# A change to a kernel

A Trainium2 kernel in Tile. Each change is traced through the code before it is run; then its result is given, and at the end why.

## The inputs

From the reference program:

~~~python
D_MODEL = 2048
BATCH = 1
SEQ = 512
DEPTH = 1
MEM_LEN = 256
EPS = 1e-6
NEG = -1e30
BIG = 1e30
NSA_HEADS = 8
NSA_KV_HEADS = 2
NSA_GROUP = NSA_HEADS // NSA_KV_HEADS
NSA_DK = 128
NSA_DV = 128
CMP_LEN = 32
CMP_STRIDE = 16
CMP_HIDDEN = 256
SEL_BLOCK = 64
SEL_TOP = 16
WINDOW = 512
NSA_QBLOCK = 64
GLA_HEADS = 4
GLA_DK = 128
GLA_DV = 256
GLA_GATE_RANK = 16
GLA_GATE_NORM = 16.0
GLA_CHUNK = 64
D_MIX = NSA_HEADS * NSA_DV + GLA_HEADS * GLA_DV
MEM_HEADS = 4
MEM_DH = 128
D_FF = -(-8 * D_MODEL // (3 * 256)) * 256
IN_SIZES = (
    NSA_HEADS * NSA_DK,
    NSA_KV_HEADS * NSA_DK, NSA_KV_HEADS * NSA_DV,
    NSA_KV_HEADS * NSA_DK, NSA_KV_HEADS * NSA_DV,
    NSA_KV_HEADS * NSA_DK, NSA_KV_HEADS * NSA_DV,
    3 * NSA_HEADS,
    GLA_HEADS * GLA_DK, GLA_HEADS * GLA_DK,
    GLA_HEADS * GLA_DV,
    GLA_GATE_RANK,
    GLA_HEADS * GLA_DV,
)
D_IN = sum(IN_SIZES)
kernel_name = 'hymba_nsa_gla_alibi_memory_block'
~~~

The reference program's inputs, by name, type and shape:

~~~text
x: float32 [1, 512, 2048]
mem: float32 [1, 256, 2048]
g_mix: float32 [1, 2048]
w_in: float32 [1, 2048, 5672]
b_nsa_gate: float32 [1, 24]
g_q: float32 [1, 128]
g_kc: float32 [1, 128]
g_ks: float32 [1, 128]
g_kw: float32 [1, 128]
pe_k: float32 [1, 32, 128]
pe_v: float32 [1, 32, 128]
w_ck1: float32 [1, 4096, 256]
w_ck2: float32 [1, 256, 128]
w_cv1: float32 [1, 4096, 256]
w_cv2: float32 [1, 256, 128]
g_nsa_out: float32 [1, 128]
w_gk2: float32 [1, 16, 512]
b_gk: float32 [1, 512]
g_gla_out: float32 [1, 256]
w_out: float32 [1, 2048, 2048]
g_cross: float32 [1, 2048]
g_mem: float32 [1, 2048]
w_cq: float32 [1, 2048, 512]
w_ck: float32 [1, 2048, 512]
w_cv: float32 [1, 2048, 512]
g_cq: float32 [1, 128]
g_ck: float32 [1, 128]
w_co: float32 [1, 512, 2048]
g_ffn: float32 [1, 2048]
w_gu: float32 [1, 2048, 11264]
w_down: float32 [1, 5632, 2048]
~~~

## The kernel

This version passes the check below. Parts that the changes do not touch are left out, as marked.

~~~python
import math
from contextlib import ExitStack
import numpy as np
import concourse.bass as bass
import concourse.tile as tile
from concourse import mybir
from concourse._compat import with_exitstack
F32 = mybir.dt.float32
F32R = mybir.dt.float32r
U32 = mybir.dt.uint32
AF = mybir.ActivationFunctionType
OP = mybir.AluOpType
AX = mybir.AxisListType
T = 512
D = 2048
KT = D // 128
MEM = 256
NT = T // 128
D_FF = 5632
NF = D_FF // 128
KP = KT // 2
NB = D_FF // 512
AHEAD = 150
EVICT = 170
NK = NF // 2
NH = 8
GH = 4
GATE_NORM = 16.0
EPS = 1e-6
HEAD_SCALE = 128.0 ** -0.5
LEVELS = (64, 32, 16, 8, 4, 2, 1)
UM = {s: 128 + 128 * n for n, s in enumerate(LEVELS)}
POFF = (0, 128, 384, 768)
PTB = 1
MIX_ORDER = (0, 1, 4, 5, 2, 3, 8, 9, 10, 11, 12, 6, 13, 14, 15, 7)
IN_ORDER = (1, 2, 8, 3, 9, 4, 10, 5, 11, 6, 12, 7, 13)
TOFF = (0, 512, 896, 1152)
W_SUM, W_NORM, W_LEVEL = 3, 2, 2
LAG = 3
SUMS = ((80, 190, 16), (222, 268, 4), (298, 311, 2), (323, 388, 10))
LATE_SUMS = 12
SV = {}
# ... lines 43 to 48 left out
NSV = _n
@with_exitstack
def hybrid_block(ctx: ExitStack, tc: tile.TileContext, x_t, mem_t, sv, cmat, umask, w_a, w_r67, w_v, w_vg, w_v3,
                 w_vsw, w_gk2, w_c1, w_c2, w_out, w_cq, w_ck, w_cv, w_co, w_gu, w_down, y_t):
    nc = tc.nc
    V, S, G, PE = nc.vector, nc.scalar, nc.gpsimd, nc.tensor
    const = ctx.enter_context(tc.tile_pool(name="const", bufs=1))
    held = ExitStack()
    pool_b = held.enter_context(tc.tile_pool(name="sbb", bufs=1))
    first = ExitStack()
    pool = first.enter_context(tc.tile_pool(name="sba", bufs=1, side="right"))
    LATE = {"X", "P", "PH", "PL", "Q", "n", "e", "st", "ss", "sm", "mn", "cf"}
    dram = ctx.enter_context(tc.tile_pool(name="dram", bufs=8, space=bass.MemoryType.DRAM))
    psp = ctx.enter_context(tc.tile_pool(name="ps", bufs=1, space=bass.MemoryType.PSUM))
    def sb(shape, tag, bufs, dt=F32):
        return (pool_b if tag in LATE else pool).tile(shape, dt, name=tag, tag=tag, bufs=bufs)
    def small(tag, bufs):
        return sb([128, 32], tag, bufs)
    def triple(tag):
        return small(tag, 2)[:, :3 * NT].rearrange("p (a i) -> p a i", i=NT)
    for tag, n, bufs in (("wh", 1024, 3), ("wl", 1024, 3), ("w", 1024, 2)):
        sb([128, n], tag, bufs, F32 if tag == "w" else F32R)
    def bank(tag):
        return psp.tile([128, 512], F32, name=tag, tag=tag, bufs={"mm": 3, "s": 2, "t": 2, "o": 1}[tag])
    BUFS = {"X": 32, "KV": 12, "M": 4, "Q": 4, "st": 4, "e": 2, "q1": 2, "n": 3, "on": 3, "rs": 1, "ss": 1}
    def row(tag, dt=F32):
        return sb([128, 512], tag, BUFS[tag], dt)
    last_mm = [None]
    def mm(*args, **kw):
        last_mm[0] = PE.matmul(*args, **kw)
    class Flows:
        def __init__(self):
            self.now, self.live, self.marks = 0, [], []
        def start(self, gen):
            f = [0, gen]
            self.live.append(f)
            self.step(f)
        def step(self, f):
            try:
                f[0] = self.now + next(f[1])
            except StopIteration:
                self.live.remove(f)
        def tick(self):
            self.now += 1
            while self.marks and self.marks[0][0] <= self.now:
                self.marks.pop(0)[1]()
            for f in list(self.live):
                if f[0] <= self.now:
                    self.step(f)
        def until(self, ready):
            while not ready():
                self.tick()
        def drain(self):
            self.until(lambda: not self.live)
    flows = Flows()
    td = [dram.tile([128, 2048], F32, name="td", tag="td", bufs=NK) for kp in range(NK)]
    def add_quarters(j, accumulate):
        dst = [td[i % NK][:, 1024 * (i // NK):1024 * (i // NK) + 1024] for i in (j, j - NK)]
        def go():
            if accumulate:
                i = G.dma_start(dst[0], dst[1] if j >= NK else w_down[1, j], accum_op=OP.add, max_dma_last_dim=2048)
            else:
                i = G.dma_start(dst[0], w_down[0 if j >= NK else 3, j % NK])
            tc.add_manual_dep(i.ins, last_mm[0].ins.name,
                              mybir.DependencyInfo(mybir.DependencyClass.Sync, mybir.DependencyReason.DATA),
                              reason="in its turn")
        return go
# ... lines 116 to 118 left out
    def split(hi, lo, src, gain=None):
        if gain is None:
            return S.copy(hi, src), V.tensor_sub(lo, src, hi)
        return (S.activation(hi, src, AF.Copy, scale=gain),
                V.scalar_tensor_tensor(lo, src, gain, hi, op0=OP.mult, op1=OP.subtract))
    last_cast = [None]
    def split_row(src, gain=None, tag="X"):
        pair = row(tag, F32R), row(tag, F32R)
        last_cast[0] = split(*pair, src, gain)[0]
        return pair
    class Weights:
        def __init__(self, src, cols, cut=1024, ahead=400, raws=(), step=1024):
            self.src, self.cols, self.cut, self.step, self.raws, self.parts = src, cols, cut, step, raws, []
            self.done = False
            if ahead:
                with tc.high_priority(offset=ahead):
                    while len(self.parts) * cut < cols:
                        self.load()
# ... lines 137 to 149 left out
        def __call__(self, a, n):
            if a // self.cut == len(self.parts):
                self.load()
            hi, lo = self.parts[a // self.cut]
            c = a % self.cut
            return hi[:, c:c + n], lo[:, c:c + n]
    def mm3(ps, lhs, rhs, start, stop, again=False):
        mm(ps, lhs[0], rhs[0], start=start, stop=False, skip_group_check=again)
        mm(ps, lhs[0], rhs[1], start=False, stop=False, skip_group_check=again)
        mm(ps, lhs[1], rhs[0], start=False, stop=stop, skip_group_check=again)
    def part(pair, a, n):
        return pair[0][:, a:a + n], pair[1][:, a:a + n]
    held_vecs = const.tile([128, 192], F32, name="vecs")
    vecs = held_vecs[:, :NSV]
    ident = const.tile([128, 128], F32, name="ident")
    cm = pool.tile([128, 640], F32, name="cm")
    nc.sync.dma_start(vecs, sv)
    S.preload_act_table_set("natural_log_exp_and_others")
    ones_r = pool.tile([128, 128], F32R, name="ones_r")
    dist, cdist = cm[:, 0:512], cm[:, 512:640]
    def vec(name, i=0, p=slice(0, 128)):
        a = SV[name][0] + i
        return vecs[p, a:a + 1]
    eps, one = vec("eps"), vec("one")
    ones = pool.tile([128, 64], F32, name="ones")
# ... lines 175 to 185 left out
    def inv_rms(dst, src, n, tmp):
        S.activation(dst, src, AF.Ln, bias=eps, scale=1.0 / n)
        S.activation(dst, dst, AF.Exp, scale=-0.5)
        S.activation(tmp, dst, AF.Square)
        V.scalar_tensor_tensor(tmp, src, n * EPS, tmp, op0=OP.add, op1=OP.mult)
        V.tensor_scalar(tmp, tmp, -0.5 / n, 1.5, op0=OP.mult, op1=OP.add)
        V.tensor_mul(dst, dst, tmp)
    def column_sums(sq, cols=T, tag="n", ps="s", wait=1, ahead=0):
        hi, lo = row(tag, F32R)[:, :cols], row(tag, F32R)[:, :cols]
        with tc.high_priority(offset=ahead):
            split(hi, lo, sq)
        yield wait
        ps = bank(ps)[:, :cols]
        mm(ps, ones_r, hi, start=True, stop=False)
        mm(ps, ones_r, lo, start=False, stop=True)
        return ps
    def token_norm(ss, n, cols=T):
        rs = row("rs")[:, :cols]
        ps = yield from column_sums(ss, cols, ahead=200)
        inv_rms(rs, ps, n, row("n")[:, :cols])
        return rs
    def token_norm_col(ss, n, tiles, more=None):
        ps = bank("s")
        for i in range(tiles):
            mm(ps[:, i:i + 1], ss[:, 128 * i:128 * i + 128], one, start=True, stop=more is None)
            if more is not None:
                mm(ps[:, i:i + 1], more[:, 128 * i:128 * i + 128], one, start=False, stop=True)
        rc = const.tile([128, 8], F32, name="rc", tag="rc", bufs=4)[:, :tiles]
        inv_rms(rc, ps[:, :tiles], n, const.tile([128, 32], F32, name="rt", tag="rt", bufs=1)[:, :tiles])
        return rc
    def head_norm(ps, rs, gain, dst, cols=T):
# ... lines 217 to 221 left out
        sq = row("n")[:, :cols]
# ... lines 223 to 231 left out
    def wide(dt=F32):
        return sb([128, 544], "KS", 4, dt)
    def project(w, src, cols=T, m=128):
        ps = bank("mm")
        for kt in range(len(src)):
            mm3(ps[:m, :cols], w(m * kt, m), src[kt], start=kt == 0, stop=kt == len(src) - 1)
            if kt % (2 * T // cols) == 1:
                flows.tick()
        return ps[:m, :cols]
    def natural(src, lhs, cols, n, before=None, after=None, tags=("mm", "mm", "o", "mm"), fine=False):
        acc = [bank(tags[i]) for i in range(n)]
        for kq in range(4):
# ... lines 244 to 258 left out
    def natural_end(acc, a, b, r, dst):
        out = []
        for i, t in enumerate(acc):
            d = dst(i)
            out.append(d)
            if isinstance(d, tuple):
                split(*d, t[:, a:b], r[:, i:i + 1])
            else:
                S.activation(d, t[:, a:b], AF.Copy, scale=r[:, i:i + 1])
        return out
    def spill(t):
        d = dram.tile([128, 512], F32, name="spill")
        G.dma_start(d, t)
        return d
    xg = []
    ss = row("ss")
    first_x = []
    def load_x(kt):
        xr = row("st")
        with tc.high_priority(offset=0 if kt < 4 else 40 if kt < 8 else 100):
# ... lines 279 to 286 left out
        sq = row("n")
        with tc.high_priority(offset=200 if kt == KT - 1 else -20 if kt < 4 else 0):
            S.activation(sq, xr, AF.Square)
            V.tensor_add(ss, ss, sq)
    def x_ahead(kq):
        while kq and len(xg) < min(4 * kq + 4, KT):
            load_x(len(xg))
        if kq == 3:
            flows.start(x_norm())
    def x_lhs(kt, i):
        if kt == len(xg):
            load_x(kt)
        return part(xg[kt], 128 * i, 128)
    norm = {}
    def x_norm():
        norm["row"] = yield from token_norm(ss, D)
        norm["col"] = token_norm_col(ss, D, NT)
# ... lines 304 to 309 left out
    rc2 = small("rc2", 1)[:, :NT]
# ... lines 311 to 317 left out
    gates = pool.tile([128, NT, 24], F32, name="gates")
    def in_tile(n):
        return project(Weights(w_a[n], 2048), xg)
# ... lines 321 to 332 left out
        S.activation(gates, gates, AF.Exp, scale=-1.0)
        V.tensor_scalar(gates, gates, 1.0, None, op0=OP.add)
# ... lines 335 to 351 left out
    fold = pool.tile([128, 64], F32, name="fold")
# ... lines 353 to 355 left out
    def steps(t, *dims):
        return type(t)(t.tensor, t.offset, [t.ap[0], *dims])
    def block(j):
        a = 128 * (j // 2) if j % 2 else 256 + 128 * (j // 2)
        return slice(a, a + 128)
# ... lines 361 to 366 left out
        S.activation(t1, pz, AF.Abs, bias=b)
        S.activation(t1, t1, AF.Exp, scale=-1.0)
        S.activation(t1, t1, AF.Ln, bias=one)
        la = row("q1")
        V.tensor_scalar(la, pz, b, 0.0, op0=OP.add, op1=OP.min)
# ... lines 372 to 382 left out
        at = sb([128, 1280], "P", 2)
        G.memset(at[:, :512], 0.0)
        diag = at[:, :512].rearrange("p (j i) -> p j i", i=128)
        def place(s, ps):
            if s == 0:
                m = um[0][:, 0:128][:, None, :].to_broadcast([128, NT, 128])
                V.copy_predicated(diag, m, ps.rearrange("p (j i) -> p j i", i=128))
                return
            c = UM[s]
            k = 64 // s
            m = um[c // 512][:, c % 512:c % 512 + 128].rearrange("p (u n s) -> p u n s", u=2, s=s)
            V.copy_predicated(steps(at, (256 + s, 2), (128, 2), (2 * s, k), (1, s)),
                              m[:, :, None].to_broadcast([128, 2, 2, k, s]),
                              steps(ps, (s, 2), (128, 2), (2 * s, k), (1, s)))
        yield 1
        ps = bank("s")
# ... lines 399 to 402 left out
        def level(s, ex):
            def v(t):
                return t.rearrange("p (n t s) -> p n t s", t=2, s=s)
            V.tensor_mul(v(ex)[:, :, 0], v(k)[:, :, 0], v(ex)[:, :, 0])
            if s == 256:
                for a, b in ((256, 384), (384, 256)):
                    V.tensor_mul(ex[:, a:a + 128], q[:, b:b + 128], ex[:, a:a + 128])
            else:
                V.tensor_mul(v(ex)[:, :, 1], v(q)[:, :, 0 if s == 128 else 1], v(ex)[:, :, 1])
            return ex
# ... lines 413 to 461 left out
        before = None
# ... lines 463 to 489 left out
        sq, s1 = row("on"), row("on")
# ... lines 491 to 504 left out
        ps = in_tile(2 * h)
# ... lines 506 to 527 left out
    def compress_unit(acc, which, lu, halves):
        w = Weights(w_c1[which, lu], 2048)
        for l in range(8):
            c = 128 * (l % 4)
            hi, lo = w(256 * l, 256)
            both = (acc[:, :256], halves[l // 4][:, c:c + 128], hi)
            high = (acc[:64, :256], halves[l // 4][:, c:c + 64], lo)
            first, last = lu == 0 and l == 0, lu == 3 and l == 7
            for i, m in enumerate((both, high) if first else (high, both)):
                mm(*m, start=first and i == 0, stop=last and i == 1)
            if l % 4 == 3:
                flows.tick()
# ... lines 540 to 546 left out
        S.activation(h1, pre, AF.Exp, scale=-1.0)
        V.tensor_scalar(h1, h1, 1.0, None, op0=OP.add)
# ... lines 549 to 558 left out
    def short_rows(n):
        us = []
        for kv in range(2):
            ps = in_tile(n + kv)
            u = row("KV")
            V.tensor_mul(u, ps, rs)
            us.append(u)
        return us
# ... lines 567 to 569 left out
    vc = pool.tile([96, 256], F32R, name="vc")
    done = set()
    def finish(gen, name):
        yield from gen
        done.add(name)
# ... lines 575 to 612 left out
    def nsa_head(h, ps):
# ... lines 614 to 617 left out
        sq = row("n")
# ... lines 619 to 629 left out
        V.tensor_scalar(sl, sl, slope, None, op0=OP.mult)
# ... lines 631 to 637 left out
        def coefficients(b):
            V.reciprocal(cf[:, b, :], sm[:, b, :])
            V.tensor_mul(cf[:, b, :], cf[:, b, :], gates[:, :, 3 * h + b])
        pc, pc3 = sb([128, NT, 32], "pc", 1), sb([128, NT, 3, 32], "pc3", 1)
        def visible(i, s):
            V.scalar_tensor_tensor(pc[:, i], cdist[:, 32 * i:32 * i + 32], sl[:, i:i + 1], s, op0=OP.mult, op1=OP.add)
        def weigh_blocks():
            V.tensor_reduce(mn[:, 0, :], pc, axis=AX.X, op=OP.min)
            V.tensor_sub(pc, mn[:, 0, :][:, :, None].to_broadcast([128, NT, 32]), pc)
            V.tensor_mul(pc, pc, sc[:, :, None].to_broadcast([128, NT, 32]))
            S.activation(pc, pc, AF.Exp)
            V.reduce_sum(sm[:, 0, :], pc, axis=AX.X)
            coefficients(0)
            V.tensor_mul(pc3, pc[:, :, None, :].to_broadcast([128, NT, 3, 32]),
                         cf[:, 0, :][:, :, None, None].to_broadcast([128, NT, 3, 32]))
        ps_ = []
        def scale(b):
            coefficients(1 + b)
            for i in range(NT):
                n = 128 * (i + 1)
                pi = ps_[b][:, POFF[i]:POFF[i] + n]
                V.tensor_scalar(pi, pi, cf[:, 1 + b, i:i + 1], None, op0=OP.mult)
# ... lines 660 to 694 left out
        for b in range(2):
            pt = sb([128, 1280], "PH", PTB, F32R), sb([128, 1280], "PL", PTB, F32R)
            def turn(j):
                n = 128 * (NT - j)
                tp = bank("t")
                for i in range(j, NT):
                    PE.transpose(tp[:, 128 * (i - j):128 * (i - j) + 128],
                                 ps_[b][:, POFF[i] + 128 * j:POFF[i] + 128 * j + 128], ident)
                split(*part(pt, TOFF[j], n), tp[:, :n])
            def weigh(j):
                n = 128 * (NT - j)
                mm3(o[:, 128 * j:], part(vsw[j], 256 * b + 128 * kv, 128), part(pt, TOFF[j], n),
                    start=False, stop=b == 1 and j == NT - 1)
# ... lines 708 to 720 left out
        sq = row("on")
# ... lines 722 to 735 left out
    def swish_gate(m, ps):
        t = row("st")
        G.dma_start(t, mix[8 + m])
        r1, e = row("q1"), row("st")
        V.tensor_mul(r1, ps, rs)
        S.activation(e, r1, AF.Exp, scale=-1.0)
        S.activation(e, e, AF.Ln, bias=one)
        S.activation(e, e, AF.Exp, scale=-1.0)
        V.tensor_mul(r1, r1, e)
        V.tensor_mul(t, t, r1)
        mix[8 + m] = spill(t) if m < 6 else t
    for n in IN_ORDER:
        ps = in_tile(16 + n)
# ... lines 749 to 753 left out
    ps = [bank("mm") for _ in range(2)]
# ... lines 755 to 772 left out
    ss = row("ss")
    x1g, x1d = [], []
    mem = {"k": [], "v": []}
    def load_mem(kt, hi, lo, raw, squares):
        t = row(raw)
        (nc.sync if squares else G).dma_start(t, mem_t[:, MEM * kt:MEM * kt + 512])
# ... lines 779 to 785 left out
        sq = row("n" if kt else "rs")
        S.activation(sq, t, AF.Square)
        if kt:
            V.tensor_add(mem["ss"], mem["ss"], sq)
# ... lines 790 to 808 left out
    def mem_norm():
        s = mem["ss"][:, :MEM]
        V.tensor_add(s, s, mem["ss"][:, MEM:])
        yield 1
        mem["col"] = token_norm_col(s, D, 2)
# ... lines 814 to 817 left out
        ss, f, tmp = [small(t, 2)[:, :8] for t in ("sm", "mn", "cf")]
# ... lines 819 to 843 left out
    def project_keys():
        flows.start(mem_norm())
        acc_k = [bank("t"), bank("t")]
        for kq in range(4):
            w = Weights(w_ck[kq], 2048)
            for k in range(4):
                kt = 4 * kq + k
                for i in range(2):
                    mm3(acc_k[i], part(mem["k"][kt], 128 * i, 128), w(512 * k, 512), start=kt == 0, stop=kt == KT - 1)
                flows.tick()
        flows.start(mem_keys(acc_k))
# ... lines 855 to 862 left out
    for m in range(KT):
        ps = begun[m] if m < 2 else project(Weights(w_out[m], 2048), mixp)
        added = V.tensor_add(xs[m], ps, xs[m])
        if m % 2 == 0:
            x1d.append(dram.tile([128, 1024], F32, name="x1", tag="x1", bufs=KP))
# ... lines 868 to 881 left out
    def cross_norm(ss):
        yield 1
        r = token_norm_col(ss, D, NT)
        r2 = const.tile([128, 8], F32, name="rc", tag="rc", bufs=4)[:, :4]
        V.tensor_mul(r2, r, r)
        rc.extend((r, r2))
    flows.start(cross_norm(ss))
    oc = []
    def cross_head(h, ps, wait):
# ... lines 891 to 894 left out
        sq = row("n")
        S.activation(sq, ps, AF.Square)
        yield 3
        pn = bank("s")
        for i in range(NT):
            mm(pn[:, i:i + 1], sq[:, 128 * i:128 * i + 128], one, start=True, stop=True)
        cf = triple("cf")
        sc, tmp, v = cf[:, 0], cf[:, 1], cf[:, 2]
# ... lines 903 to 907 left out
        for a in range(2):
            yield 1
            s = bank("s")
            for i in range(2):
                mm3(s[:, MEM * i:MEM * i + MEM], part(q, 128 * (2 * a + i), 128), part(ckp, MEM * h, MEM),
                    start=True, stop=True)
            p = row("e")
            two = slice(2 * a, 2 * a + 2)
            V.tensor_reduce(mn[:, 0, two], s.rearrange("p (i n) -> p i n", i=2), axis=AX.X, op=OP.max, negate=True)
            V.tensor_mul(mn[:, 0, two], mn[:, 0, two], sc[:, two])
            for i in range(2):
                j = 2 * a + i
                S.activation(p[:, MEM * i:MEM * i + MEM], s[:, MEM * i:MEM * i + MEM], AF.Exp,
                             bias=mn[:, 0, j:j + 1], scale=sc[:, j:j + 1], accum_out=sm[:, 0, j:j + 1])
            V.reciprocal(mn[:, 1, two], sm[:, 0, two])
            for i in range(2):
                j = 2 * a + i
                pi = p[:, MEM * i:MEM * i + MEM]
                V.tensor_scalar(pi, pi, mn[:, 1, j:j + 1], None, op0=OP.mult)
            halves.append(p)
        yield 3
# ... lines 929 to 942 left out
    sb([128, 24], "pad", 1)
    first.close()
    pool1 = ctx.enter_context(tc.tile_pool(name="sb1", bufs=1, side="right", reuse_waits="tile"))
    BUFS2 = {"T2": 8, "raw": 3, "qh": 5, "ql": 4, "PA": 16, "PB": 16, "C": 8, "hT": 1}
    COLS2 = {"raw": 2048, "qh": 1024, "ql": 1024, "PB": 1280}
    def sb1(tag, dt=F32):
        return pool1.tile([128, COLS2.get(tag, 512)], dt, name=tag, tag=tag, bufs=BUFS2[tag])
    for tag in ("T2", "raw", "qh", "ql"):
        sb1(tag)
    pool1.tile([128, 24], F32, name="pad")
    done_split = [None]
    def split_cols(raw, a, n):
        hi, lo = sb1("qh", F32R), sb1("ql", F32R)
        done_split[0] = split(hi[:, :n], lo[:, :n], raw[:, a:a + n])
        return hi, lo
    def wide_weights(src, ahead, queue):
        with tc.high_priority(offset=ahead):
            raw = sb1("raw")
            w = []
            for a in (0, 1024):
                queue.dma_start(raw[:, a:a + 1024], src[:, a:a + 1024])
                w.append(split_cols(raw, a, 1024))
        return lambda a, n: part(w[a // 1024], a % 1024, n)
    def behind(splits, h, wait=0):
        with tc.issue_after(splits[0].ins), tc.issue_after(splits[1].ins):
            flows.start(cross_head(h, qs[h], wait))
    def mem_again(n):
        with tc.high_priority(offset=150):
            load_mem(2 * n, row("X", F32R), row("X", F32R), "st", False)
    ws = [wide_weights(w_cq[h], 400, G) for h in (2, 3)]
    behind(done_split[0], 0)
    behind(done_split[0], 1, 4)
    qs.append(project(ws[0], x1g))
    wv = []
    def value_weights(j):
        with tc.high_priority(offset=150):
            if j % 2 == 0:
                wv.append(sb1("raw"))
            raw, a = wv[j // 2], 1024 * (j % 2)
            nc.sync.dma_start(raw[:, a:a + 1024], w_cv[j // 2, :, a:a + 1024])
            return split_cols(raw, a, 1024)
    halves = [value_weights(0)]
    behind(done_split[0], 2, 3)
    qs.append(project(ws[1], x1g))
    mem_again(0)
    with tc.issue_after(mem["split"][0].ins), tc.issue_after(mem["split"][1].ins):
        halves.append(value_weights(1))
    behind(mem["split"], 3)
    acc_v = [bank("mm"), bank("mm")]
    for j in range(8):
# ... lines 993 to 996 left out
        order = [(k, i) for k in range(2) for i in range(2)]
        for k, i in order if j < 7 else sorted(order, key=lambda o: o[1]):
            kt = 2 * j + k
            mm3(acc_v[i], part(mem["v"][kt], 128 * i, 128), part(halves[j], 512 * k, 512),
                start=kt == 0, stop=kt == KT - 1)
        flows.tick()
        flows.tick()
    cv = natural_end(acc_v, 0, 512, mem["col"], lambda i: row("st"))
    def co_part(ps, w, m, hs):
        for h in hs:
            mm3(ps, part(w, 256 * h + 128 * (m % 2), 128), oc[h], start=h == 0, stop=h == 3)
    both_raw = {}
    def raw_pair(p):
        both_raw[p] = raw = sb1("raw")
        if p < KP:
            nc.sync.dma_start(raw[:, :1024], w_co[p])
        if 0 <= p - LAG < KP:
            nc.sync.dma_start(raw[:, 1024:1536], w_gu[0, p - LAG, :, 1536:2048])
            nc.sync.dma_start(raw[:, 1536:2048], w_gu[0, p - LAG, :, 0:512])
    def co_weights(p, ahead=60):
        with tc.high_priority(offset=ahead):
            raw_pair(p)
            return split_cols(both_raw[p], 0, 1024)
# ... lines 1020 to 1033 left out
    pool2 = ctx.enter_context(tc.tile_pool(name="sb2", bufs=1, reuse_waits="tile"))
    def sb2(tag, dt=F32):
        return pool2.tile([128, COLS2.get(tag, 512)], dt, name=tag, tag=tag, bufs=BUFS2[tag])
    for tag in ("C", "hT", "PA", "PB"):
        sb2(tag)
    x1 = []
    for g in x1d:
        if len(x1) < 8:
            for c in (0, 512):
                t = sb2("PA")
                G.dma_start(t, g[:, c:c + 512])
                x1.append(t)
        else:
            t = sb2("PB")
            G.dma_start(t[:, :1024], g)
            x1 += [t[:, c:c + 512] for c in (0, 512)]
    for m in range(4):
        co_part(ps4[m], ws[m // 2], m, (3,))
    ss, ssd = sb2("hT"), dram.tile([128, 512], F32, name="ss", tag="ss", bufs=1)
    combos, x2d = [], []
    def begin_combos(m, x):
        if m % 2 == 0:
            if m < KT - 2:
                t = sb2("PB")
                both = t[:, 0:512], t[:, 512:1024], t
            else:
                both = sb2("C"), sb2("C")
            combos.append(both)
        both = combos[-1]
        S.activation(both[m % 2], x, AF.Copy, scale=vec("g_ffn", m))
        if m % 2:
            first = sb2("PA", F32R), sb2("PA", F32R)
            combos[-1] = [first, None, both]
            if m < KT - 1:
                q = both[2][:, :1024].rearrange("p (a c) -> p a c", a=2)[:, :, :256]
                split(*[t.rearrange("p (a c) -> p a c", a=2) for t in first], q)
            else:
                for i in range(2):
                    split(*part(first, 256 * i, 256), both[i][:, :256])
    def form_sums(kp):
        both = combos[kp][2]
        a, b = [[t[:, 256 * i:256 * i + 256] for i in range(2)] for t in both[:2]]
        s1 = both[2][:, 1024:] if kp < KP - 1 else sb2("C")[:, :256]
        V.tensor_add(s1, a[1], b[1])
        V.tensor_sub(a[1], a[0], a[1])
        V.tensor_sub(a[0], s1, a[0])
        V.tensor_sub(b[0], b[0], a[0])
        rest = sb2("PB", F32R), sb2("PB", F32R)
        combos[kp][1] = rest
        if kp < KP - 1:
            split(*rest, both[2])
        else:
            split(*part(rest, 0, 512), both[0])
            split(*part(rest, 512, 512), both[1])
            split(*part(rest, 1024, 256), s1)
    def factor(kp, a, i):
        return part(combos[kp][a > 1], 256 * (0, 1, 3, 4, 0, 1, 2)[a] + 128 * i, 128)
    def add_tile(m):
        xr = x1[m]
        if m < 4:
            ps = ps4[m]
        else:
            ps = bank("mm")
            co_part(ps, ws[m // 2], m, range(4))
        V.tensor_add(xr, ps, xr)
        if m % 4 == 0:
            x2d.append(dram.tile([128, 2048], F32, name="x2", tag="x2", bufs=4))
        S.dma_start(x2d[-1][:, 512 * (m % 4):512 * (m % 4) + 512], xr)
        begin_combos(m, xr)
        sq = ss if m == 0 else sb2("C")
        S.activation(sq, xr, AF.Square)
        if m == 1:
            G.dma_start(ssd, sq)
        elif m:
            G.dma_start(ssd if m % 2 else ss, sq, accum_op=OP.add)
    kept = [None] * KP
    def weights_1(n, kp):
        raw = sb1("raw")
        nc.sync.dma_start(raw[:, :1536], w_gu[n, kp, :, 512:2048])
        V.tensor_sub(raw[:, 0:1024], raw[:, 0:1024], raw[:, 512:1536])
        a = split_cols(raw, 0, 1024)
        V.tensor_add(raw[:, 1536:2048], raw[:, 0:512], raw[:, 1024:1536])
        kept[kp] = sb1("T2")
        S.copy(kept[kp], raw[:, 1536:2048])
        b = split_cols(raw, 1024, 1024)
        return part(b, 512, 512), part(b, 0, 512), part(a, 0, 512), part(a, 512, 512)
    def weights_2(n, kp):
        raw = sb1("raw")
        nc.sync.dma_start(raw[:, :1024], w_gu[n, kp, :, 0:1024])
        V.tensor_sub(raw[:, 1024:1536], raw[:, 0:512], kept[kp])
        a = split_cols(raw, 0, 1024)
        b = split_cols(raw, 1024, 512)
        return part(a, 0, 512), part(b, 0, 512), part(a, 512, 512)
    def weights_a(kp):
        p = kp + LAG
        with tc.high_priority(offset=60):
            if p >= KP:
                if p not in both_raw:
                    both_raw[p] = raw = sb1("raw")
                    for i in range(2):
                        if kp + i < KP:
                            nc.sync.dma_start(raw[:, 1024 * i:1024 * i + 512], w_gu[0, kp + i, :, 1536:2048])
                            nc.sync.dma_start(raw[:, 1024 * i + 512:1024 * i + 1024], w_gu[0, kp + i, :, 0:512])
                            both_raw[p + i] = raw
                a = split_cols(both_raw[p], 1024 * ((p - KP) % 2), 1024)
            else:
                a = split_cols(both_raw[p], 1024, 1024)
        return part(a, 0, 512), part(a, 512, 512)
    splits_b = {}
    def weights_b(n, kp):
        raw = sb1("raw")
        nc.sync.dma_start(raw[:, :1536], w_gu[n, kp, :, 512:2048])
        V.tensor_sub(raw[:, 0:1024], raw[:, 0:1024], raw[:, 512:1536])
        a = split_cols(raw, 0, 1024)
        V.tensor_add(raw[:, 1536:2048], raw[:, 0:512], raw[:, 1024:1536])
        kept[kp] = sb1("T2")
        S.copy(kept[kp], raw[:, 1536:2048])
        b = split_cols(raw, 1536, 512)
        splits_b[kp] = done_split[0]
        return part(b, 0, 512), part(a, 0, 512), part(a, 512, 512)
    def weights_c(n, kp):
        raw = sb1("raw")
        nc.sync.dma_start(raw[:, :1024], w_gu[n, kp, :, 0:1024])
        V.tensor_sub(raw[:, 0:512], raw[:, 0:512], kept[kp])
        a = split_cols(raw, 0, 1024)
        return part(a, 0, 512), part(a, 512, 512)
    def product(banks, kp, a, w, start, stop, again):
        for i in range(2):
            mm3(banks[i], factor(kp, a, i), w, start=start, stop=stop, again=again)
    PHASE_1 = (4, 0, 5, 3)
    PHASE_2 = (1, 2, 6)
    def phase(load, banks, plan, middle, last, fresh, ahead, extra, fence=()):
        ws = {}
        def weights(kp):
            with tc.high_priority(offset=AHEAD if kp > 1 else ahead), ExitStack() as behind:
                if kp == 2:
                    for i in fence:
                        behind.enter_context(tc.issue_after(i.ins))
                ws[kp] = load(kp)
        for kp in range(2):
            weights(kp)
        for p, a in enumerate(plan):
            for kp in range(2):
                product(banks[p], kp, a, ws[kp][p], fresh and kp == 0, False, not fresh)
        for kp in range(2, KP):
            weights(kp)
            for p in last if kp == KP - 1 else middle:
                product(banks[p], kp, plan[p], ws[kp][p], False, kp == KP - 1, not fresh)
            for go in extra.get(kp, ()):
                go()
    GRP = [range(g, min(g + 2, NB)) for g in range(0, NB, 2)]
    hd = [dram.tile([128, 7 * 512 * len(g)], F32, name="h", tag=f"h{g[0]}", bufs=1) for g in GRP]
    def turn(hs, n, k, tag="s"):
        def go():
            ps = [bank(tag), bank(tag)]
            for f in range(2):
                c = 256 * k + 128 * f
                for i in range(NT):
                    PE.transpose(ps[f][:, 128 * i:128 * i + 128], hs[i][:, c:c + 128], ident)
            e, o, a, b = [sb1("T2") for _ in range(4)]
            S.copy(e, ps[0])
            S.copy(o, ps[1])
            x, y = slice(0, 256), slice(256, 512)
            V.tensor_sub(a[:, x], e[:, y], o[:, y])
            V.tensor_sub(b[:, x], e[:, x], e[:, y])
            V.tensor_sub(a[:, y], a[:, x], e[:, x])
            V.tensor_add(b[:, y], o[:, x], a[:, y])
            d = hd[n // 2].rearrange("q (p c) -> q p c", p=7)
            c = 512 * (n % 2) + 256 * k
            S.dma_start(d[:, 0, c:c + 256], e[:, x])
            for p, t in ((1, o), (3, a), (5, b)):
                S.dma_start(d[:, p:p + 2, c:c + 256], t.rearrange("q (p c) -> q p c", p=2))
        return go
    first_banks = [bank("t"), bank("t")], [bank("s"), bank("s")]
    def first_products(kp, w):
        for i, banks in enumerate(first_banks):
            product(banks, kp, i, w[i], kp == 0, kp == KP - 1, False)
    for p in range(KP):
        if 1 <= p < KP - 1:
            ws.append(co_weights(p + 1))
        if p >= LAG:
            w = weights_a(p - LAG)
        for m in (2 * p, 2 * p + 1):
            add_tile(m)
        if p >= LAG:
            first_products(p - LAG, w)
        if 0 < p < KP - 1:
            form_sums(p - 1)
    for kp in range(KP - LAG, KP):
        first_products(kp, weights_a(kp))
    tw = {(step, kp): dram.tile([128, 1024], F32, name="tw", tag="tw", bufs=8) for kp in range(4) for step in (1, 3)}
    def make_sum(step, kp, accumulate):
        def go():
            src = ((w_down[0, kp], w_down[1, kp]) if step == 1 else (w_down[2, kp], td[kp][:, 1024:]))[accumulate]
            if accumulate:
                i = G.dma_start(tw[step, kp], src, accum_op=OP.add, max_dma_last_dim=2048)
            else:
                i = G.dma_start(tw[step, kp], src)
            tc.add_manual_dep(i.ins, last_mm[0].ins.name,
                              mybir.DependencyInfo(mybir.DependencyClass.Sync, mybir.DependencyReason.DATA),
                              reason="in its turn")
        return go
    assert len(sums) == 2 * LATE_SUMS
    ready_made = sums + [make_sum(*k, accumulate) for k in tw for accumulate in range(2)]
    def two_sums():
        return {kp: [ready_made.pop(0)] for kp in (3, 7) if ready_made}
    rc2 = []
    gate = []
    hs = None
    fence = ()
    for n in range(NB):
        if n == 0:
            b1, bp = first_banks
            u, c11 = [sb2("C") for _ in range(2)], [sb2("C") for _ in range(2)]
            with tc.high_priority(offset=2 * EVICT):
                for i in range(2):
                    fa = S.copy(u[i], b1[i])
                for i in range(2):
                    fv = V.tensor_add(c11[i], u[i], bp[i])
            bu, b2, b3 = [bank("mm"), bank("mm")], [bank("mm"), bank("o")], [bank("t"), bank("t")]
            def last_sums():
                with tc.high_priority(offset=AHEAD):
                    for kp in (KP - 2, KP - 1):
                        with tc.issue_after(splits_b[kp - KP + 3][0].ins), tc.issue_after(splits_b[kp - KP + 3][1].ins):
                            form_sums(kp)
            phase(lambda kp: weights_b(n, kp), (bu, b2, b3), (4, 5, 3), (1, 2, 0), (0, 1, 2), True, 40,
                  {2: [last_sums]}, (fa, fv))
        else:
            b1 = c11 = [bank("mm"), bank("mm")]
            bu = [bank("s"), bank("s")]
            b2 = [bank("t"), bank("t")]
            b3 = [bank("mm"), bank("o")]
            phase(lambda kp: weights_1(n, kp), (bu, b1, b2, b3), PHASE_1, (2, 3, 1, 0), (1, 0, 2, 3), True, AHEAD, two_sums(),
                  fence)
            u = [sb2("C") for _ in range(2)]
        c22 = [sb2("C") for _ in range(2)]
        with tc.high_priority(offset=EVICT):
            for i in range(2):
                if n:
                    fa = S.copy(u[i], b1[i])
                V.tensor_add(u[i], u[i], bu[i])
            for i in range(2):
                V.tensor_add(c22[i], u[i], b2[i])
            for i in range(2):
                fv = V.tensor_add(c22[i], c22[i], b3[i])
        extra = {}
        if hs:
            extra = {2: [turn(hs, n - 1, 0)], 4: [turn(hs, n - 1, 1)], 6: [lambda: gate.append(last_mm[0])]}
            extra.update(two_sums())
        if n == 0:
            def scales():
                ss2 = sb2("C")
                G.dma_start(ss2, ssd)
                rc2.append(token_norm_col(ss, D, NT, ss2))
            phase(lambda kp: weights_c(n, kp), (b2, b3), (2, 6), (0, 1), (0, 1), False, AHEAD, {3: [scales]}, (fv,))
            rc2 = rc2[0]
        else:
            phase(lambda kp: weights_2(n, kp), (b1, b2, b3), PHASE_2, (1, 0, 2), (0, 1, 2), False, AHEAD, extra,
                  (fa, fv))
        g1, g2 = [sb2("C") for _ in range(2)], [sb2("C") for _ in range(2)]
        with tc.high_priority(offset=EVICT):
            for i in range(2):
                fa = S.activation(g1[i], c11[i], AF.Silu, scale=rc2[:, i:i + 1])
            for i in range(2):
                V.tensor_add(g2[i], u[i], b2[i])
            for i in range(2):
                fv = V.tensor_add(u[i], u[i], b3[i])
        fence = fa, fv
        for i in range(2):
            S.activation(g2[i], g2[i], AF.Silu, scale=rc2[:, 2 + i:3 + i])
        for i in range(2):
            V.scalar_tensor_tensor(g1[i], u[i], rc2[:, i:i + 1], g1[i], op0=OP.mult, op1=OP.mult)
        for i in range(2):
            V.scalar_tensor_tensor(g2[i], c22[i], rc2[:, 2 + i:3 + i], g2[i], op0=OP.mult, op1=OP.mult)
        hs = g1 + g2
    STEPS = ((6,), (0, 3), (4, 5), (1, 2))
    quad = [(i, j) for i in range(2) for j in range(2)]
    groups, dw = {}, {}
    SPLIT_AT = {(1, 3): (1, 6)}
    for s in (1, 2, 3):
        SPLIT_AT[s, 4], SPLIT_AT[s, 5] = (s, 10), (s, 14)
        if s > 1:
            SPLIT_AT[s, 0], SPLIT_AT[s, 1], SPLIT_AT[s, 2], SPLIT_AT[s, 3] = (s - 1, 18), (s, 2), (s, 4), (s, 6)
    h_raw = {}
    def split_h(step, g):
        n = 512 * len(GRP[g])
        for a in STEPS[step]:
            hi, lo = sb2("PB", F32R), sb2("PB", F32R)
            split(hi[:, :n], lo[:, :n], h_raw.pop((a, g))[:, :n])
            groups[a, g] = hi, lo
    def load_h(step, g):
        n = 512 * len(GRP[g])
        for a in STEPS[step]:
            raw = h_raw[a, g] = sb2("PB")
            i = G.dma_start(raw[:, :n], hd[g][:, a * n:a * n + n])
            if step == 0 and g in (2, 3):
                tc.add_manual_dep(i.ins, gate[-1].ins.name,
                                  mybir.DependencyInfo(mybir.DependencyClass.Sync, mybir.DependencyReason.DATA),
                                  reason="in its turn")
        if (step, g) not in SPLIT_AT:
            split_h(step, g)
    def late_splits(step, kp):
        for (s, g), at in SPLIT_AT.items():
            if at == (step, kp):
                with tc.issue_after(done_split[0][0].ins), tc.issue_after(done_split[0][1].ins):
                    split_h(s, g)
    def load_w(step, kp):
        with tc.high_priority(offset=AHEAD):
            raw = sb1("raw")
            x, y = raw[:, :1024], raw[:, 1024:]
            if step == 0:
                nc.sync.dma_start(x, w_down[3, kp])
                nc.sync.dma_start(y, w_down[3, kp + 1])
            elif step == 1:
                nc.sync.dma_start(x, w_down[0, kp])
                nc.sync.dma_start(y, tw.get((1, kp), w_down[1, kp]))
            elif step == 2:
                nc.sync.dma_start(raw, td[kp])
                x, y = y, x
# ... lines 1353 to 1365 left out
    def down_product(step, r, kp, which):
        a, c = STEPS[step][r], 256 * (kp % 4)
        fresh = (step, r) != (2, 0)
        for x in which:
            i, j = quad[x]
            mm3(banks[r][x], part(groups[a, kp // 4], c + 128 * i, 128), part(dw[step, kp][r], 512 * j, 512),
                start=fresh and kp == 0, stop=kp == NK - 1, again=not fresh)
    res = {}
    def turn_x2(m, raw):
        b, j = m // 8, m % 8 // 4
        if m % 8 == 0:
            res[1, b] = [sb1("T2") for _ in range(4)]
            if b:
                res[0, b] = [sb2("C") for _ in range(4)]
            else:
                res[0, b] = [sb2("PA") for _ in range(4)]
        ps = bank("t")
        for i in range(NT):
# ... lines 1384 to 1387 left out
    def store(x, a, b):
        i, j = quad[x]
        c = 1024 * b + 512 * j
        nc.sync.dma_start(y_t[2 * a + i, :, c:c + 512], res[a, b][x])
    def gather(op, a, b, src, x, last=False, halves=False):
        if halves:
            i, j = quad[x]
            for c, queue in ((0, nc.sync), (256, nc.scalar)):
                op(res[a, b][x][:, c:c + 256], res[a, b][x][:, c:c + 256], src[x][:, c:c + 256])
                n = 1024 * b + 512 * j + c
                queue.dma_start(y_t[2 * a + i, :, n:n + 256], res[a, b][x][:, c:c + 256])
            return
        op(res[a, b][x], res[a, b][x], src[x])
        if last:
            store(x, a, b)
    def gather_all(*steps):
        for s in steps:
            for x in range(4):
                gather(*s[:4], x, *s[4:])
    ADD, SUB = V.tensor_add, V.tensor_sub
    SETS = ("mm", "o", "t", "t"), ("s", "s", "mm", "mm")
# ... lines 1409 to 1411 left out
    for step, plan in enumerate(STEPS):
        rs_ = range(len(plan))
        if step == 0:
            banks[0] = banks[1]
        elif step == 1:
            banks = [[bank(t) for t in SETS[r]] for r in rs_]
        elif step == 2:
            banks[1] = [bank(t) for t in SETS[1]]
        else:
            banks = [[bank(t) for t in SETS[r]] for r in rs_]
        for kp in range(NK):
# ... lines 1423 to 1425 left out
            if kp in (1, NK - 1):
                for r in rs_ if kp == 1 or step == 2 else reversed(rs_):
                    for x in range(4):
                        for k in (kp - 1, kp):
                            down_product(step, r, k, (x,))
                        if step == 3 and kp == NK - 1:
                            gather(ADD, *((0, 0), (1, 0))[r], banks[r], x, True, (r, x) == (0, 3))
            elif 1 < kp < NK - 2:
                for r in rs_:
                    down_product(step, r, kp, range(4))
            if step == 0 and kp % 2 and 5 <= kp < 21:
                for m in (kp - 5, kp - 4):
                    if m % 4 == 0:
                        raw = sb1("raw")
                        nc.sync.dma_start(raw, x2d[m // 4])
                    turn_x2(m, raw)
            if step == 0 and kp in (2, 4):
                turn(hs, NB - 1, kp // 2 - 1, "t")()
            if step == 0 and kp in (5, 11):
                load_h(0, len(GRP) - (2 if kp == 5 else 1))
            if step < 3 and kp % 4 == 3:
                load_h(step + 1, kp // 4)
        if step < 3:
            load_h(step + 1, len(GRP) - 1)
        with tc.high_priority(offset=EVICT):
            if step == 0:
                gather_all((ADD, 0, 1, banks[0]))
            elif step == 1:
                gather_all((ADD, 0, 1, banks[1]), (ADD, 1, 1, banks[1]), (ADD, 0, 0, banks[0]))
            elif step == 2:
                u = [sb2("C") for x in range(4)]
                for x in range(4):
                    S.copy(u[x], banks[0][x])
# ... lines 1459 to 1461 left out
        if step == 2:
            for x in range(4):
                store(x, 0, 1)
            gather_all((SUB, 1, 1, u, True), (ADD, 1, 0, u))
_OUT = (4, 128, 2048)
def _a_tiles(w):
    k, n = w.shape
    return np.ascontiguousarray(w.reshape(k // 128, 128, n // 128, 128).transpose(2, 1, 0, 3)).reshape(
        n // 128, 128, k)
def _b_group(w):
    return np.ascontiguousarray(w.reshape(4, 4, 128, w.shape[1]).transpose(0, 2, 1, 3)).reshape(4, 128, -1)
# ... lines 1473 to 1501 left out
    tiles = []
# ... lines 1503 to 1512 left out
    def col(v):
        return v.reshape(-1, 128).T
    sv = np.zeros((128, NSV), f)
    def put(name, v):
        s = SV[name]
        sv[:, s[0]:s[1]] = v
# ... lines 1519 to 1528 left out
    def c1(w):
        return np.ascontiguousarray(w.reshape(4, 8, 128, 256).transpose(0, 2, 1, 3)).reshape(4, 128, 2048)
    def c2(w):
        return w.reshape(2, 128, 128).transpose(1, 0, 2)
# ... lines 1533 to 1552 left out
def kernel(**inputs):
    import concourse.bacc as bacc
    from concourse.bass_utils import run_bass_kernel_spmd
    arrays = _pack(inputs)
    nc = bacc.Bacc("TRN2", target_bir_lowering=False, num_devices=1)
    args = [nc.dram_tensor(k, v.shape, mybir.dt.from_np(v.dtype), kind="ExternalInput").ap()
            for k, v in arrays.items()]
    args.append(nc.dram_tensor("out_0_dram", _OUT, F32, kind="ExternalOutput").ap())
    with tile.TileContext(nc) as tc:
        hybrid_block(tc, *args)
    r = run_bass_kernel_spmd(nc, [arrays], core_ids=[0])
    return r.results[0]["out_0_dram"].reshape(1, T, D)
~~~

## The check

Each version is built for the chip and then run in the instruction-level simulator with its race detector on. The run must end, and the outputs must be finite and agree with the reference within bounds. A version can fail by a data race, a semaphore race, a deadlock, NaN or inf, wrong values, a read of memory that it has not written, or a refusal by the build. The simulator fills memory that was never written with NaN and refuses most reads of bytes that still belong to an earlier tile. Tile gives a tile its slot at its first write; tiles of one tag take their slots in the order in which the code first writes them, while other ready work may be reordered; a deadlock over slots is found when the kernel is built.

## Change 1, to the kernel above

~~~diff
--- before.py
+++ after.py
@@ -1100,12 +1100,26 @@
             x2d.append(dram.tile([128, 2048], F32, name="x2", tag="x2", bufs=4))
         S.dma_start(x2d[-1][:, 512 * (m % 4):512 * (m % 4) + 512], xr)
         begin_combos(m, xr)
-        sq = ss if m == 0 else sb2("C")
-        S.activation(sq, xr, AF.Square)
-        if m == 1:
-            G.dma_start(ssd, sq)
-        elif m:
-            G.dma_start(ssd if m % 2 else ss, sq, accum_op=OP.add)
+    squares = {}
+    def load_square(m, gate):
+        t = squares[m] = sb2("C") if m else ss
+        i = G.dma_start(t, x2d[m // 4][:, 512 * (m % 4):512 * (m % 4) + 512])
+        tc.add_manual_dep(i.ins, gate.ins.name,
+                          mybir.DependencyInfo(mybir.DependencyClass.Sync, mybir.DependencyReason.DATA),
+                          reason="in its turn")
+    def add_squares(now, then):
+        def go():
+            with tc.issue_after(done_split[0][0].ins):
+                for m in now:
+                    S.activation(squares[m], squares[m], AF.Square)
+            for m in now:
+                if m == 1:
+                    G.dma_start(ssd, squares[m])
+                elif m:
+                    G.dma_start(ssd if m % 2 else ss, squares[m], accum_op=OP.add)
+            for m in then:
+                load_square(m, last_mm[0])
+        return go
     kept = [None] * KP
     def weights_1(n, kp):
         raw = sb1("raw")
@@ -1221,6 +1235,13 @@
             form_sums(p - 1)
     for kp in range(KP - LAG, KP):
         first_products(kp, weights_a(kp))
+        if kp == KP - 3:
+            for m in range(5):
+                load_square(m, last_mm[0])
+        elif kp == KP - 2:
+            add_squares((0, 1, 2), ())()
+        else:
+            add_squares((3, 4), ())()
     tw = {(step, kp): dram.tile([128, 1024], F32, name="tw", tag="tw", bufs=8) for kp in range(4) for step in (1, 3)}
     def make_sum(step, kp, accumulate):
         def go():
@@ -1251,19 +1272,28 @@
                 for i in range(2):
                     fv = V.tensor_add(c11[i], u[i], bp[i])
             bu, b2, b3 = [bank("mm"), bank("mm")], [bank("mm"), bank("o")], [bank("t"), bank("t")]
+            with tc.issue_after(fv.ins):
+                for m in range(5, 9):
+                    load_square(m, last_mm[0])
             def last_sums():
                 with tc.high_priority(offset=AHEAD):
                     for kp in (KP - 2, KP - 1):
                         with tc.issue_after(splits_b[kp - KP + 3][0].ins), tc.issue_after(splits_b[kp - KP + 3][1].ins):
                             form_sums(kp)
             phase(lambda kp: weights_b(n, kp), (bu, b2, b3), (4, 5, 3), (1, 2, 0), (0, 1, 2), True, 40,
-                  {2: [last_sums]}, (fa, fv))
+                  {2: [last_sums, add_squares((5, 6), (9, 10))], 3: [add_squares((7, 8), (11, 12))],
+                   4: [add_squares((9, 10), (13, 14))], 5: [add_squares((11, 12), (15,))], 6: [add_squares((13, 14), ())],
+                   7: [add_squares((15,), ())]}, (fa, fv))
+            G.dma_start(ss, ssd, accum_op=OP.add)
         else:
             b1 = c11 = [bank("mm"), bank("mm")]
             bu = [bank("s"), bank("s")]
             b2 = [bank("t"), bank("t")]
             b3 = [bank("mm"), bank("o")]
-            phase(lambda kp: weights_1(n, kp), (bu, b1, b2, b3), PHASE_1, (2, 3, 1, 0), (1, 0, 2, 3), True, AHEAD, two_sums(),
+            extra = two_sums()
+            if n == 1:
+                extra[2] = [scales]
+            phase(lambda kp: weights_1(n, kp), (bu, b1, b2, b3), PHASE_1, (2, 3, 1, 0), (1, 0, 2, 3), True, AHEAD, extra,
                   fence)
             u = [sb2("C") for _ in range(2)]
         c22 = [sb2("C") for _ in range(2)]
@@ -1281,30 +1311,40 @@
             extra = {2: [turn(hs, n - 1, 0)], 4: [turn(hs, n - 1, 1)], 6: [lambda: gate.append(last_mm[0])]}
             extra.update(two_sums())
         if n == 0:
-            def scales():
-                ss2 = sb2("C")
-                G.dma_start(ss2, ssd)
-                rc2.append(token_norm_col(ss, D, NT, ss2))
-            phase(lambda kp: weights_c(n, kp), (b2, b3), (2, 6), (0, 1), (0, 1), False, AHEAD, {3: [scales]}, (fv,))
-            rc2 = rc2[0]
+            phase(lambda kp: weights_c(n, kp), (b2, b3), (2, 6), (0, 1), (0, 1), False, AHEAD,
+                  {}, (fv,))
         else:
             phase(lambda kp: weights_2(n, kp), (b1, b2, b3), PHASE_2, (1, 0, 2), (0, 1, 2), False, AHEAD, extra,
                   (fa, fv))
-        g1, g2 = [sb2("C") for _ in range(2)], [sb2("C") for _ in range(2)]
+        g1 = [sb2("C") for _ in range(2)] if n else c11
+        g2 = [sb2("C") for _ in range(2)]
         with tc.high_priority(offset=EVICT):
-            for i in range(2):
-                fa = S.activation(g1[i], c11[i], AF.Silu, scale=rc2[:, i:i + 1])
+            if n:
+                for i in range(2):
+                    fa = S.activation(g1[i], c11[i], AF.Silu, scale=rc2[0][:, i:i + 1])
             for i in range(2):
                 V.tensor_add(g2[i], u[i], b2[i])
             for i in range(2):
                 fv = V.tensor_add(u[i], u[i], b3[i])
-        fence = fa, fv
-        for i in range(2):
-            S.activation(g2[i], g2[i], AF.Silu, scale=rc2[:, 2 + i:3 + i])
-        for i in range(2):
-            V.scalar_tensor_tensor(g1[i], u[i], rc2[:, i:i + 1], g1[i], op0=OP.mult, op1=OP.mult)
-        for i in range(2):
-            V.scalar_tensor_tensor(g2[i], c22[i], rc2[:, 2 + i:3 + i], g2[i], op0=OP.mult, op1=OP.mult)
+        fence = (fa, fv) if n else (fv,)
+        def gates(u=u, c22=c22, g1=g1, g2=g2, first=n == 0):
+            r = rc2[0]
+            if first:
+                for i in range(2):
+                    S.activation(g1[i], g1[i], AF.Silu, scale=r[:, i:i + 1])
+            for i in range(2):
+                S.activation(g2[i], g2[i], AF.Silu, scale=r[:, 2 + i:3 + i])
+            for i in range(2):
+                V.scalar_tensor_tensor(g1[i], u[i], r[:, i:i + 1], g1[i], op0=OP.mult, op1=OP.mult)
+            for i in range(2):
+                V.scalar_tensor_tensor(g2[i], c22[i], r[:, 2 + i:3 + i], g2[i], op0=OP.mult, op1=OP.mult)
+        if n:
+            gates()
+        else:
+            def scales(gates=gates):
+                with tc.issue_after(last_mm[0].ins):
+                    rc2.append(token_norm_col(ss, D, NT))
+                gates()
         hs = g1 + g2
     STEPS = ((6,), (0, 3), (4, 5), (1, 2))
     quad = [(i, j) for i in range(2) for j in range(2)]
~~~

### Trace

1. The hunks in order.
 - `add_tile`: the inline Square and its accumulating DMAs are removed. `load_square` reloads a row of x2 from DRAM `x2d` into `ss` (tag hT) or a "C" tile, with a Sync edge to a matmul. `add_squares` squares in place, then adds into `ssd` (DRAM) or `ss` (SBUF).
 - First-products tail: loads 0..4, then squares 0..4, around kp = 5, 6, 7.
 - n == 0, first phase: loads 5..8 under `issue_after(fv.ins)`; extras at kp 2..7 handle 5..15; then `G.dma_start(ss, ssd, accum_op=OP.add)`.
 - n == 1, first phase: `extra[2] = [scales]`.
 - n == 0, second phase: the `{3: [scales]}` extra goes. `g1` becomes `c11`, and the Silu and product lines move into `gates`, run inside `scales`. Touched: tag C (8 slots), PSUM tag "s" (2 banks), `rc` and `rc2`.

2. Who writes the reloaded bytes? `S.dma_start(x2d[-1][:, 512 * (m % 4):...], xr)` for all m = 0..15 runs before the p loop ends. `load_square(m)` reads `x2d[m // 4][:, 512 * (m % 4):...]`: m = 0 gives tile 0, columns 0..511; m = 7 gives tile 1, columns 1536..2047; m = 15 gives tile 3, columns 1536..2047. The DRAM read depends on a tracked DRAM write. The source is written in full.

3. Do the sums cover each m once? Now-lists: (0,1,2), (3,4), (5,6), (7,8), (9,10), (11,12), (13,14), (15,). m = 0 is squared in `ss`; m = 1 starts `ssd`; odd m add to `ssd`, even m to `ss`. Each `then` list precedes its use: 9,10 are loaded at kp 2 and squared at kp 4; 15 is loaded at kp 5 and squared at kp 7. The last add brings `ssd` into `ss`, so `token_norm_col(ss, D, NT)` without `more` has the whole sum. All accumulates are issued from GpSimd, which the Trainium skill requires for accumulation in a DMA. Sum correct.

4. Does `issue_after(fv.ins)` around loads 5..8 order anything? `fv` is on the Vector engine and the loads are on gpsimd; the edge applies only to instructions on the engine of `fv`. It adds no edge, and no correctness rests on it, since the manual Sync dep names an earlier matmul.

5. C slots in the first phase of n = 0, in first-write order. C1, C2 are the pair of m = 14, 15 (live until `form_sums(7)`). C3..C6 are squares 1..4. C7, C8 are `u`; C9, C10 are `c11`, which reuse slots of finished squares. Squares 5..8 are C11..C14. With C1, C2, `u`, `c11` live (6), two slots remain: squares 5, 6 take them and 7, 8 wait for them. Squares 5, 6 finish after an ACT edge to the split of `weights_b(0, 2)`, which needs only raw, qh, ql, T2 slots. Then 7, 8 start.

6. Can `form_sums(7)` be starved? Its `s1` is `sb2("C")`, next in the order after square 8. It needs square 7 or 8 to finish: `add_squares((7, 8), (11, 12))` at kp 3, edged to the split of `weights_b(0, 3)`. That split does not need kp 7's factors; matmuls of kp 2 and 3 use combos 2 and 3. So `s1` gets a slot, C1, C2 and `s1` are released, and squares 9..15 pass through four slots. No cycle here.

7. C slots at the end of n = 0. `c22` takes 2, `g2` takes 2 through `V.tensor_add(g2[i], u[i], b2[i])`. Live: `u` 2, `c11` 2 (now also `g1`), `c22` 2, `g2` 2. That is 8 of 8. All are still read by the deferred `gates`: `u` and `c22` by the `scalar_tensor_tensor` lines, `g1` and `g2` there and later as `hs`. In the old code `u` and `c22` were released inside n = 0. Now nothing in C is released before `gates` has run. Question: what must happen before `gates` runs?

8. `gates` needs `r = rc2[0]`, made by `token_norm_col`, whose first line is `ps = bank("s")`. Tag "s" has `"s": 2`. In n = 1, `bu = [bank("s"), bank("s")]`. `PHASE_1 = (4, 0, 5, 3)` has `bu` as banks[0], and the `for p, a in enumerate(plan)` loop starts it at p = 0 for kp = 0 and 1. `scales` is the extra of kp = 2. So both `bu` tiles are first written before the norm's bank and hold both slots. The norm's bank is the third tile of the tag and waits for one to be released.

9. When is `bu` released? It accumulates until kp = 7 and is read only after the phase, in `V.tensor_add(u[i], u[i], bu[i])`. The `u` there is n = 1's new `u = [sb2("C") for _ in range(2)]`, first written by `S.copy(u[i], b1[i])`. This copy needs a C slot, and step 7 leaves 0.

10. Could any C slot open another way? The squares are all finished by the n = 0 accumulates, and their slots are already counted as reused by `c22` and `g2`. The pair of m = 14, 15 and `s1` went at `form_sums(7)`. `turn(hs, 0, ...)`, which would release `g1` and `g2`, is in n = 1's second phase and reads values that `gates` must first produce. So even one slot for `u[0]` is unavailable.

11. Could a different "s" bank open? The `bp` pair of `first_banks` was released by `c11` in n = 0; those are the two slots `bu` now holds. PSUM is 3 + 2 + 2 + 1 = 8 banks, all assigned to tags, so there is no spare. In the old place, n = 0's second phase used t, mm, o banks only and "s" was free.

12. The cycle closes: norm bank "s" → release of `bu` → write of n = 1's `u` → release of a C slot → `gates` of n = 0 → `rc2[0]` → norm bank "s". Priority and reordering cannot break it, because each link is a data dependency or a slot release, and order within tag "s" is fixed by the code.

13. Remaining places. The name `gates` is rebound from the NSA tile; its printed reader in the heads, `coefficients`, belongs to heads consumed earlier. `fence = (fv,)` at n = 0 is a tuple that the loop accepts. `extra` is rebuilt after the first phase, so `scales` is not run twice. `rc2` is a list indexed `[0]` consistently in the printed lines. New operands are fp32 SBUF and DRAM tiles on ACT, Vector and SWDGE, which are legal.

14. Weighing: data paths and sums hold. The slot cycle is certain on every schedule and would be met when slots are assigned, during the build. No earlier fault was found. The forecast is a deadlock over slots involving "s" and "C" in n = 1's first phase.

Verdict before the run: it deadlocks (chance of passing: 4 in 100).

### Result

The version deadlocked.

~~~text
DeadlockException: Deadlock detected!
Tile s_9991 (needed by I-9992, InstMatmult from kernel.py::78) is waiting for a slot of tag 's' (without tag= or offset=, a tile's tag is its name) of pool 'ps' (bufs=2); all of that tag's slots are held by s_9871, s_9872.
Tile C_10204 (needed by I-10208, InstTensorCopy from kernel.py::1303) is waiting for a slot of tag 'C' (without tag= or offset=, a tile's tag is its name) of pool 'sb2' (bufs=8); all of that tag's slots are held by C_9367, C_9368, C_9369, C_9370, C_9703, C_9704, C_9863, C_9864.
Tile raw_10410 (needed by I-10411, InstDMACopy from kernel.py::1136) is waiting for a slot of tag 'raw' (without tag= or offset=, a tile's tag is its name) of pool 'sb1' (bufs=3); all of that tag's slots are held by raw_10274, raw_10327, raw_10357.
If the tiles on a line above must be live at the same time, raise bufs= for their tag or give some of them another tag.
  line 1601, in kernel: with tile.TileContext(nc) as tc:
~~~

## Trying a fix

Steps 7 to 12 found this cycle: s_9991 is the norm's bank behind `bu` (s_9871, s_9872), and C_10204 is n = 1's `u` behind eight tiles that `gates` must free. The norm must take its bank before `bu`; `gates`, which needs none, can stay at kp 2.

~~~diff
--- before.py
+++ after.py
@@ -1293,5 +1293,6 @@
             extra = two_sums()
             if n == 1:
-                extra[2] = [scales]
+                scales()
+                extra[2] = [gates]
             phase(lambda kp: weights_1(n, kp), (bu, b1, b2, b3), PHASE_1, (2, 3, 1, 0), (1, 0, 2, 3), True, AHEAD, extra,
                   fence)
@@ -1342,8 +1343,7 @@
             gates()
         else:
-            def scales(gates=gates):
+            def scales():
                 with tc.issue_after(last_mm[0].ins):
                     rc2.append(token_norm_col(ss, D, NT))
-                gates()
         hs = g1 + g2
     STEPS = ((6,), (0, 3), (4, 5), (1, 2))
~~~

The norm now writes the first "s" tile of n = 1, after `bp` is released, and needs only the finished sums. `inv_rms` frees the bank for `bu`. At kp 2 the name `gates` is still n = 0's function; it frees `u` and `c22`, four C slots for n = 1's four tiles. Before `turn` reads `hs`, `gates` has been traced. The remaining risk is a fault in the square reloads or their accumulates that the deadlock hid. Chance of passing: 85 in 100.

The patched version passed the check.

The run confirms the cure (not run on a chip): the cycle is gone and the reloads pass. Only the norm's deferral to kp 2 is given up. Corrections: "eight tiles that `gates` must free": it frees four; `g1` and `g2` await `turn`. "n = 1's four tiles": `u` and `c22` only; its `g1` and `g2` follow. "needs only the finished sums": also an `rc` slot, the `rt` slot and the `issue_after` edge.

## Why change 1 failed

The deciding rule, slots given at first write and in code order within a tag, is stated under "The check". The kernel before the change kept to it with `{3: [scales]}` in n = 0's second phase, whose products use `mm`, `o` and `t` banks, so "s" was free. Its inline gate lines released `u` and `c22` before n = 1 needed C.

On a chip. The build stops while the instructions are being ordered, so no program exists and nothing reaches a chip.

The trace in hindsight. The forecast was right, and steps 7 to 12 decided it: the full tags "s" and "C" and their waiting writers are those of the message's first two lines. Its third line is a `weights_2` load waiting for a `raw` slot, which the trace did not name; it is no link of the cycle, and the passing patch leaves that tag alone. Step 13 rests partly on left-out lines: that the NSA heads have read the old `gates` before the name is rebound. The patched version keeps the reloads and sums of steps 2 to 6, and they passed there. It also keeps the gates at kp 2 of n = 1, so deferring them was harmless once the norm had its bank. The trace named no second fault, and the run showed none.

To carry over. When a computation is deferred into a later phase, list the slots its inputs keep live and the PSUM bank it needs. Then check whether the tiles already holding that bank's tag can be freed without one of the kept slots.
